# A change to a kernel

A Trainium2 kernel in Tile. Each change is traced through the code before it is run; then its result is given, and at the end why.

## The inputs

From the reference program:

~~~python
D_MODEL = 1024
BATCH = 1
SEQ = 1024
DEPTH = 1
CHUNK = 64
Q_BLOCK = 128
D_MIX = D_MODEL
DIFF_HEADS = 4
DIFF_QK_DIM = 64
DIFF_V_DIM = 2 * DIFF_QK_DIM
DIFF_WIDTH = DIFF_HEADS * DIFF_V_DIM
MLA_HEADS = 4
MLA_Q_RANK = 256
MLA_KV_RANK = 128
MLA_NOPE_DIM = 128
MLA_ROPE_DIM = 64
MLA_QK_DIM = MLA_NOPE_DIM + MLA_ROPE_DIM
MLA_V_DIM = 128
MLA_WIDTH = MLA_HEADS * MLA_V_DIM
ROPE_THETA = 10000.0
REL_BUCKETS = 32
REL_MAX_DIST = 128
RMS_EPS = 1e-6
NEG_INF = -1e30
COL_DIFF_Q = DIFF_HEADS * 2 * DIFF_QK_DIM
COL_DIFF_K = DIFF_HEADS * 2 * DIFF_QK_DIM
COL_DIFF_V = DIFF_WIDTH
COL_MLA_CQ = MLA_Q_RANK
COL_MLA_CKV = MLA_KV_RANK
COL_MLA_KR = MLA_ROPE_DIM
COL_GATE = D_MIX
IN_COLS = COL_DIFF_Q + COL_DIFF_K + COL_DIFF_V + COL_MLA_CQ + COL_MLA_CKV + COL_MLA_KR + COL_GATE
kernel_name = "hybrid_diffattn_mla_parallel_heads"
_drawn_inputs = setup_inputs
def setup_inputs(seed: int = 0) -> dict:
    key = jax.random.key(seed)
    ks = jax.random.split(key, 24)
    f32 = jnp.float32
    nrm = lambda k, shape, s: jax.random.normal(k, shape, f32) * s
    gain = lambda k, shape: 1.0 + 0.1 * jax.random.normal(k, shape, f32)
    x = jax.random.normal(ks[0], (BATCH, SEQ, D_MODEL), f32)
    c = jax.random.normal(ks[1], (BATCH, D_MODEL), f32)
    offset = jax.random.randint(ks[2], (BATCH, 1), 0, 1024, dtype=jnp.int32) * CHUNK
    positions = (offset + jnp.arange(SEQ, dtype=jnp.int32)[None, :]).astype(jnp.int32)
    return {
        "x": x,
        "c": c,
        "positions": positions,
        "rel_bias": nrm(ks[3], (REL_BUCKETS, DIFF_HEADS), 0.5),
        "ada_w": nrm(ks[4], (DEPTH, D_MODEL, 3 * D_MODEL), 0.5 * D_MODEL ** -0.5),
        "ada_b": nrm(ks[5], (DEPTH, 3 * D_MODEL), 0.02),
        "norm_g": gain(ks[6], (DEPTH, D_MODEL)),
        "w_in": nrm(ks[7], (DEPTH, D_MODEL, IN_COLS), D_MODEL ** -0.5),
        "diff_q_norm": gain(ks[8], (DEPTH, DIFF_QK_DIM)),
        "diff_k_norm": gain(ks[9], (DEPTH, DIFF_QK_DIM)),
        "diff_lambda": nrm(ks[10], (DEPTH, 4, DIFF_QK_DIM), 0.1),
        "diff_sub_norm": gain(ks[11], (DEPTH, DIFF_V_DIM)),
        "mla_q_a_norm": gain(ks[12], (DEPTH, MLA_Q_RANK)),
        "mla_kv_a_norm": gain(ks[13], (DEPTH, MLA_KV_RANK)),
        "w_uq": nrm(ks[14], (DEPTH, MLA_Q_RANK, MLA_HEADS * MLA_QK_DIM), MLA_Q_RANK ** -0.5),
        "w_uk": nrm(ks[15], (DEPTH, MLA_KV_RANK, MLA_HEADS * MLA_NOPE_DIM), MLA_KV_RANK ** -0.5),
        "w_uv": nrm(ks[16], (DEPTH, MLA_KV_RANK, MLA_HEADS * MLA_V_DIM), MLA_KV_RANK ** -0.5),
        "mla_q_norm": gain(ks[17], (DEPTH, MLA_QK_DIM)),
        "mla_k_norm": gain(ks[18], (DEPTH, MLA_QK_DIM)),
        "w_out": nrm(ks[19], (DEPTH, D_MIX, D_MODEL), D_MIX ** -0.5),
    }
def setup_inputs(seed=0):
    import zlib
    import numpy as np
    out = dict(_drawn_inputs(seed))
    spreads = {}
    factors = {'rel_bias': 3.541,
     'ada_b': 5.018,
     'norm_g': 4.028,
     'diff_q_norm': 8.0,
     'diff_k_norm': 8.0,
     'diff_lambda': 8.0,
     'diff_sub_norm': 4.566,
     'mla_q_a_norm': 8.0,
     'mla_kv_a_norm': 8.0,
     'w_uq': 4.119,
     'w_uk': 4.461,
     'mla_q_norm': 8.0,
     'mla_k_norm': 8.0}
    for name, (base, spread) in spreads.items():
        noise = np.random.default_rng([zlib.crc32(name.encode()), seed]).standard_normal(out[name].shape)
        drawn = base * np.exp(spread * noise) if base else spread * noise
        out[name] = __import__('jax').numpy.asarray(drawn.astype(out[name].dtype))
    for name, factor in factors.items():
        out[name] = (out[name] * factor).astype(out[name].dtype)
    return out
~~~

## The kernel

This version passes the check below. Parts that the changes do not touch are left out, as marked.

~~~python
import math
from contextlib import ExitStack
import concourse.bass as bass
import concourse.tile as tile
from concourse import mybir
from concourse.masks import make_identity
F32 = mybir.dt.float32
F32R = mybir.dt.float32r
I32 = mybir.dt.int32
AF = mybir.ActivationFunctionType
ALU = mybir.AluOpType
AX = mybir.AxisListType
PSUM = bass.MemoryType.PSUM
DRAM = bass.MemoryType.DRAM
P = 128
S = 1024
D = 1024
NT = S // P
KT = D // P
EPS = 1e-6
BIG = 1e30
MAGIC = 12582912.0
THRESH = (1, 2, 3, 4, 5, 6, 7, 8, 12, 16, 23, 32, 46, 64, 91)
LAM_INIT = 0.8 - 0.6 * math.exp(-0.3 * 0)
CQ, CKV, KR = 256, 128, 64
COL_DQ, COL_DK, COL_DV, COL_MLA, COL_G = 0, 512, 1024, 1536, 1984
INV_2PI_LIMBS = 6
W1 = 7
MID = 1
MID0 = 5
EARLY = 2
GEMVS = 2
BANKS = {"a": 2, "b": 3, "c": 2, "t": 1}
GMIN = -88.0
FIRST = "acactc"
FILL = (1, 1, 1, 1, 1, 1, 1, 1, 1, 1, 0, 0)
STAGES = {"st": 2, "mst": 3}
EVAC = 300
WRAW = 4
W_LONG, W_ALL = 4, 10
PARTIAL = 2
ORDER = (12, 13, 14, 16, 15, 17, 18, 19)
M0_LOAD = 10
BIAS_AT = (2, 4, 6, 7)
GAINS = 4
class Fused:
    def __init__(self, ctx, tc, ins, out, general, tagname, flag=None):
        self.flag = flag
        self.ctx, self.tc, self.nc = ctx, tc, tc.nc
        self.i, self.out = ins, out
        self.general = general
        self.pre = tagname
    def pool(self, ctx, name, bufs=1, **kw):
        return ctx.enter_context(self.tc.tile_pool(name=self.pre + name, bufs=bufs, **kw))
    def mm3(self, out, wh, wl, xh, xl, start, stop):
        t = self.nc.tensor
        t.matmul(out, wh, xh, start=start, stop=False)
        t.matmul(out, wh, xl, start=False, stop=False)
        t.matmul(out, wl, xh, start=False, stop=stop)
    def rstd(self, out, ss, scale, pool, tag="rs"):
        a, v = self.nc.scalar.activation, self.nc.vector
        n = out.shape[1]
        x = pool.tile([P, 8], F32, name="rsx", tag=f"{tag}vx", bufs=6)[:, :n]
        t = pool.tile([P, 8], F32, name="rst", tag=f"{tag}vt", bufs=6)[:, :n]
        a(t, ss, AF.Ln, bias=self.eps_t, scale=scale)
        a(t, t, AF.Exp, scale=-0.5)
        v.tensor_scalar(x, ss, -0.5 * scale, -0.5 * EPS, op0=ALU.mult, op1=ALU.add)
        if n == 1:
            v.scalar_tensor_tensor(x, t, x, t, op0=ALU.mult, op1=ALU.mult)
        else:
            v.tensor_tensor(x, x, t, op=ALU.mult)
            v.tensor_tensor(x, x, t, op=ALU.mult)
        v.scalar_tensor_tensor(out, x, 1.5, t, op0=ALU.add, op1=ALU.mult)
    def act_tables(self):
        self.tc.keep_in_program_order(self.nc.scalar.preload_act_table_set("natural_log_exp_and_others"))
    def constants(self):
        nc, i = self.nc, self.i
        c = self.c = self.pool(self.ctx, "const")
        self.eps_t = c.tile([P, 1], F32, name="eps_t")
        nc.vector.memset(self.eps_t, EPS)
        self.ones = c.tile([P, P], F32, name="ones")
        nc.vector.memset(self.ones, 1.0)
        self.ident = c.tile([P, P], F32, name="ident")
        make_identity(nc, self.ident)
        self.ident_r = c.tile([P, P], F32R, name="ident_r")
        nc.vector.tensor_copy(self.ident_r, self.ident)
    def load_rows(self, d, rows, srcs):
        r = 0
        for src in srcs:
            m = src.shape[1] // P
            d(rows[r : r + m], src.rearrange("o (k p) -> (o k) p", p=P))
            r += m
    def columns(self, out, rows):
        n = rows.shape[0]
        t = self.bank("t", "cols")
        self.nc.tensor.transpose(t[:, 0:n], rows, self.ident[0:n, 0:n])
        self.nc.vector.tensor_copy(out, t[:, 0:n])
    def scratch(self, tag):
        return self.tmp.tile([P, 512], F32, name="scr", tag=tag, bufs=STAGES[tag])
    def load_gains(self, t):
        i = self.i
        d = self.nc.sync.dma_start
        self.gains = t
        srcs = [i["mla_q_a_norm"], i["mla_kv_a_norm"], i["diff_sub_norm"], i["mla_q_norm"][:, 0:P], i["mla_k_norm"][:, 0:P]]
        self.load_rows(d, t[0:6, 768:896], srcs)
        for j, src in enumerate((i["diff_q_norm"], i["diff_k_norm"], i["mla_q_norm"][:, P:], i["mla_k_norm"][:, P:])):
            d(t[:, 64 * j : 64 * j + 64], src.to_broadcast([P, 64]))
        d(t[:, 256:512], i["diff_lambda"].rearrange("o f n -> o (f n)").to_broadcast([P, 256]))
    def gain_products(self):
        nc, c, t = self.nc, self.c, self.gains
        v = nc.vector
        self.gd = c.tile([P, 64], F32, name="gd")
        self.gm = c.tile([P, 64], F32, name="gm")
        cols = c.tile([P, 6], F32, name="cols2")
        self.mqa, self.mkva, self.gsub, self.gmc = cols[:, 0:2], cols[:, 2:3], cols[:, 3:4], cols[:, 4:5]
        self.nlam = c.tile([P, 1], F32, name="nlam")
        self.columns(cols, t[0:6, 768:896])
        for g, q, k, n in (
            (self.gd, t[:, 0:64], t[:, 64:128], 64),
            (self.gm, t[:, 128:192], t[:, 192:256], 192),
            (self.gmc, self.gmc, cols[:, 5:6], 192),
        ):
            v.scalar_tensor_tensor(g, q, -(float(n) ** -0.5), k, op0=ALU.mult, op1=ALU.mult)
        v.tensor_scalar(self.gsub, self.gsub, 1.0 - LAM_INIT, None, op0=ALU.mult)
        dl = t[:, 256:512].rearrange("p (a b n) -> p a b n", a=2, b=2)
        pr = t[:, 512:640].rearrange("p (a n) -> p a n", a=2)
        ls = t[:, 640:642]
        v.tensor_tensor(pr, dl[:, :, 0, :], dl[:, :, 1, :], op=ALU.mult)
        v.tensor_reduce(ls, pr, axis=AX.X, op=ALU.add)
        nc.scalar.activation(ls, ls, AF.Exp)
        v.tensor_tensor(self.nlam, ls[:, 1:2], ls[:, 0:1], op=ALU.subtract)
        v.tensor_scalar(self.nlam, self.nlam, -LAM_INIT, None, op0=ALU.add)
    def rope_tables(self):
        nc, i, c = self.nc, self.i, self.c
        v = nc.vector
        self.cc = self.tmp.tile([P, NT, 64], F32, name="cc")
        self.sc = self.tmp.tile([P, NT, 64], F32, name="sc")
        parts = [t[:, h * 256 : h * 256 + 256] for t in [self.scratch(tag) for tag in ("mst", "mst", "mst", "st")] for h in range(2)]
        raw = parts.pop()
        posi, posf, inv = raw[:, 0:NT].bitcast(I32), raw[:, NT : 2 * NT], raw[:, 2 * NT : 2 * NT + 32]
        nc.gpsimd.dma_start(posi, i["positions"].rearrange("o (t p) -> p (o t)", p=P))
        nc.gpsimd.dma_start(inv, i["cst"][:, 640:672])
        v.tensor_copy(posf, posi)
        buf = lambda: parts.pop().rearrange("p (t n) -> p t n", t=NT)
        ang = buf()
        v.tensor_tensor(
            ang, posf.unsqueeze(2).to_broadcast([P, NT, 32]),
            inv.unsqueeze(1).to_broadcast([P, NT, 32]), op=ALU.mult,
        )
        n = buf()
        stt = v.scalar_tensor_tensor
        def reduce_turns(t):
            v.tensor_scalar(n, t, MAGIC, None, op0=ALU.add)
            v.tensor_scalar(n, n, -MAGIC, None, op0=ALU.add)
            v.tensor_tensor(t, t, n, op=ALU.subtract)
        if not self.general:
            v.tensor_scalar(n, ang, 1.0 / (2.0 * math.pi), MAGIC, op0=ALU.mult, op1=ALU.add)
            v.tensor_scalar(n, n, -MAGIC, None, op0=ALU.add)
            p1 = 6.28125
            p2 = 507.0 * 2.0 ** -18
            p3 = 2.0 * math.pi - p1 - p2
            for p in (p1, p2, p3):
                stt(ang, n, -p, ang, op0=ALU.mult, op1=ALU.add)
        else:
            from decimal import Decimal, getcontext
            getcontext().prec = 60
            x = Decimal(1) / (2 * Decimal("3.14159265358979323846264338327950288419716939937510582097"))
            hi, lo, tot, f = buf(), buf(), buf(), buf()
            hi = hi.bitcast(F32R)
            v.tensor_copy(hi, ang)
            v.tensor_tensor(lo, ang, hi.bitcast(F32), op=ALU.subtract)
            limbs = []
            for j in range(1, INV_2PI_LIMBS + 1):
                x = x * 4096
                m = int(x)
                x -= m
                limbs.append(float(m) * 2.0 ** (-12 * j))
            first = True
            for limb in reversed(limbs):
                for part in (lo, hi.bitcast(F32)):
                    v.tensor_scalar(f, part, limb, None, op0=ALU.mult)
                    reduce_turns(f)
                    reduce_turns(f)
                    if first:
                        v.tensor_copy(tot, f)
                        first = False
                    else:
                        v.tensor_tensor(tot, tot, f, op=ALU.add)
                        reduce_turns(tot)
            v.tensor_scalar(ang, tot, 2.0 * math.pi, None, op0=ALU.mult)
            parts += [hi.bitcast(F32).rearrange("p t n -> p (t n)"), f.rearrange("p t n -> p (t n)")]
        y, sh, ch = n, buf(), buf()
        stt(y, ang, 0.25, ang, op0=ALU.mult, op1=ALU.mult)
        def series(out, first, last):
            v.tensor_scalar(out, y, (-1.0) ** (last // 2) / math.factorial(last), None, op0=ALU.mult)
            for d in range(last - 2, first, -2):
                stt(out, out, (-1.0) ** (d // 2) / math.factorial(d), y, op0=ALU.add, op1=ALU.mult)
        series(sh, 1, 13)
        stt(sh, sh, 1.0, ang, op0=ALU.add, op1=ALU.mult)
        series(ch, 0, 14)
        stt(ch, ch, 1.0, sh, op0=ALU.add, op1=ALU.mult)
        stt(sh, sh, -0.5, sh, op0=ALU.mult, op1=ALU.mult)
        for h in range(2):
            sl = slice(h * 32, h * 32 + 32)
            v.tensor_scalar(self.cc[:, :, sl], sh, 1.0, None, op0=ALU.add)
            v.tensor_scalar(self.sc[:, :, sl], ch, -1.0 if h == 0 else 1.0, None, op0=ALU.mult)
    def prologue(self):
        nc, i, c = self.nc, self.i, self.c
        v, a = nc.vector, nc.scalar
        xctx = ExitStack()
        self.hctx = ExitStack()
        self.rctx = ExitStack()
        spill = self.pool(self.rctx, "spill", space=DRAM)
        self.sg_d = spill.tile([8, P, S], F32, name="sg_d")
        self.gate_d = spill.tile([1, D], F32, name="gate_d")
        self.vec_d = spill.tile([4, 512], F32, name="vec_d")
        self.bias_d = spill.tile([2, 4, P, 256], F32, name="bias_d")
        self.md_d = spill.tile([2, 4, P, S], F32, name="md_d")
        self.dk_d, self.dq_d = (spill.tile([8, P, S], F32, name=f"d{n}_d") for n in "kq")
        self.mkp_d, self.mqp_d = (spill.tile([4, P, S], F32, name=f"mp{n}_d") for n in "kq")
        self.mk_d, self.mq_d = (spill.tile([4, P, S], F32, name=f"m{n}_d") for n in "kq")
        self.dv_d, self.mv_d = (spill.tile([4, P, NT, P], F32, name=f"{n}v_d") for n in "dm")
        hp = self.pool(self.hctx, "h")
        xp = self.pool(xctx, "x", side="right")
        self.hTh = hp.tile([P, KT, S], F32R, name="hTh")
        xT = [[hp.tile([P, 512], F32, name="xTk", tag="hl", bufs=2 * KT) for _ in range(KT)] for _ in range(2)]
        self.hTl = [[], []]
        self.wctx = ExitStack()
        self.wp = self.pool(self.wctx, "w")
        self.w2ctx = ExitStack()
        self.w2 = self.pool(self.w2ctx, "w2")
        self.wn = 0
        self.act_tables()
        ada = i["ada_w"][0].rearrange("(k p) n -> p k n", p=P)[:, :, 0 : 2 * D].rearrange("p k (h n) -> p k h n", h=2)
        x = i["x"][0].rearrange("(t p) n -> p t n", p=P)
        xs, adas = [], []
        unit = [], [], 448
        def load_x(s):
            xt = xp.tile([P, D], F32, name="xt", tag="xt", bufs=NT)
            nc.sync.dma_start(xt, x[:, s, :])
            xs.append(xt)
        def load_ada(k):
            t = xp.tile([P, KT, 2, P], F32, name="ada", tag="ada", bufs=4)
            for h in range(2):
                js = slice(4 * h, 4 * h + 4)
                for g in range(2):
                    nc.sync.dma_start(t[:, js, g, :], ada[:, js, g, k * P : k * P + P])
            adas.append(t)
        self.pctx = ExitStack()
        pt = self.pt = self.pool(self.pctx, "ps0", space=PSUM)
        cols = c.tile([P, 24], F32, name="cols")
        rows = [xp.tile([n, P], F32, name=f"rows{n}") for n in (KT, 3 * KT)]
# ... lines 253 to 255 left out
        sc = self.silu_c = c.tile([P, KT], F32, name="silu_c")
        def silu_columns():
            c_col = c.tile([P, KT], F32, name="c_col")
            self.columns(c_col, rows[0])
            a.activation(sc, c_col, AF.Exp, scale=-1.0)
            v.tensor_scalar(sc, sc, 1.0, None, op0=ALU.add)
            v.reciprocal(sc, sc)
            v.tensor_tensor(sc, sc, c_col, op=ALU.mult)
        ss = c.tile([P, NT], F32, name="ssx")
        rs = c.tile([P, NT], F32, name="rsx")
        self.ab = c.tile([P, KT, 2], F32, name="ab_mod")
        gs = {}
        def gemv_begin(k):
            g = gs[k] = xp.tile([P, 2, 2, P], F32, name="gemv", tag="gemv", bufs=GEMVS)
            part = xp.tile([P, 2, P], F32, name="part", tag="part", bufs=1)
            for j in range(KT // 2):
                t = part if j else g[:, 0]
                nc.gpsimd.tensor_scalar(t, adas[k][:, j], sc[:, j : j + 1], 0.0, op0=ALU.mult, op1=ALU.add)
                if j:
                    nc.gpsimd.tensor_tensor(g[:, 0], g[:, 0], t, op=ALU.add)
        def gemv(k, js=range(KT), half=False):
            ad = adas[k]
            if k not in gs:
                gs[k] = xp.tile([P, 2, 2, P], F32, name="gemv", tag="gemv", bufs=GEMVS)
# ... lines 280 to 288 left out
        def modulation(k):
            g = gs.pop(k)[:, 0]
            m = pt.tile([P, 512], F32, name="mod", tag="t", bufs=1)
            for h in range(2):
                nc.tensor.matmul(m[:, h : h + 1], g[:, h, :], self.ones[:, 0:1], start=True, stop=True)
            ab = self.ab[:, k, :]
            v.tensor_scalar(ab[:, 0:1], m[:, 1:2], adab[:, KT + k : KT + k + 1], 1.0, op0=ALU.add, op1=ALU.add)
            v.tensor_tensor(ab[:, 0:1], ab[:, 0:1], ng[:, k : k + 1], op=ALU.mult)
            v.tensor_tensor(ab[:, 1:2], m[:, 0:1], adab[:, k : k + 1], op=ALU.add)
        def normed(s):
            junk = xp.tile([P, D], F32, name="junk", tag="junk", bufs=1)
            a.activation(junk, xs[s], AF.Square, accum_out=ss[:, s : s + 1])
            self.rstd(rs[:, s : s + 1], ss[:, s : s + 1], 1.0 / D, c)
            nc.gpsimd.tensor_scalar(xs[s], xs[s], rs[:, s : s + 1], 0.0, op0=ALU.mult, op1=ALU.add)
        def bank_for(tag):
            return pt.tile([P, 512], F32, name="xT", tag=tag, bufs=BANKS[tag])
        def transposed(b, j, k, t):
            nc.tensor.transpose(t[:, j * P : j * P + P], xs[4 * b + j][:, k * P : k * P + P], self.ident)
        def copied(b, k, t, act=False):
            if act:
                a.copy(xT[b][k], t)
            else:
                v.tensor_copy(xT[b][k], t)
        def modulated(b, k):
            h32 = xp.tile([P, 512], F32, name="h32", tag="h32", bufs=3)
            sl = slice(512 * b, 512 * b + 512)
            a.activation(h32, xT[b][k], AF.Identity, bias=self.ab[:, k, 1:2], scale=self.ab[:, k, 0:1])
            a.copy(self.hTh[:, k, sl], h32)
            self.hTl[b].append(hp.tile([P, 512], F32R, name="hTl", tag="hl", bufs=2 * KT))
            nc.gpsimd.tensor_tensor(self.hTl[b][k], h32, self.hTh[:, k, sl].bitcast(F32), op=ALU.subtract)
        acc = {}
        def step(k, between, mid):
            n = unit[2]
            hi, lo = unit[0][k], unit[1][k]
            for s in range(W1):
                if k == 0:
                    tag = "aaccbbb"[s]
                    acc[s] = pt.tile([P, 512], F32, name="u1", tag=tag, bufs=BANKS[tag])
# ... lines 327 to 336 left out
        def bias_steps():
            tile = lambda: xp.tile([P, 512], F32, name="bias", tag="bias", bufs=4)
            flat = lambda t: t.rearrange("p (h n) -> p h n", h=2)
            rb, flip = (xp.tile([n, P], F32, name=f"{nm}") for nm, n in (("rb", 32), ("flip", P)))
# ... lines 341 to 368 left out
        def load(k):
            load_ada(k)
            raws[k] = self.fetch_rows(COL_MLA, k, 448)
# ... lines 372 to 375 left out
        E = mybir.EngineType
# ... lines 377 to 379 left out
        with self.tc.manual_schedule(engines={E.PE, E.DVE, E.Activation, E.Pool}):
# ... lines 381 to 398 left out
            self.load_gains(xp.tile([P, D], F32, name="gains", tag="junk", bufs=1))
# ... lines 400 to 428 left out
            for k in range(1, KT):
# ... lines 430 to 440 left out
                if k == GAINS:
                    self.gain_products()
                if k in BIAS_AT:
                    next(bias, None)
        xctx.close()
# ... lines 446 to 461 left out
    def bank(self, tag, name):
        return self.pt.tile([P, 512], F32, name=name, tag=tag, bufs=BANKS[tag])
    def fetch_rows(self, col, k, n):
        w = self.i["w_in"][0].rearrange("(k p) n -> p k n", p=P)
        raw = self.wp.tile([P, 512], F32, name="wraw", tag="wraw", bufs=WRAW)[:, :n]
        self.nc.sync.dma_start(raw, w[:, k, col : col + n])
        return raw
    def weight_pair(self):
        pool, bufs = (self.wp, W_LONG) if self.wn % W_ALL < W_LONG else (self.w2, W_ALL - W_LONG)
        self.wn += 1
        return [pool.tile([P, 512], F32R, name=f"w{x}", tag=f"w{x}", bufs=bufs) for x in "hl"]
    def split_rows(self, unit, raw, pool):
        nc = self.nc
        hi, lo, n = unit
        h, l = (t[:, :n] for t in self.weight_pair())
        nc.scalar.copy(h, raw)
        (nc.gpsimd if pool else nc.vector).tensor_tensor(l, raw, h.bitcast(F32), op=ALU.subtract)
        hi.append(h)
        lo.append(l)
    def load_unit(self, col, n):
        unit = [], [], n
        for k in range(KT):
            self.split_rows(unit, self.fetch_rows(col, k, n), k % 2)
        return unit
    def unit_mm(self, acc, s, k, unit):
        hi, lo, n = unit
        sl = slice(s * P, s * P + P)
        self.mm3(acc[:, :n], self.hTh[:, k, sl], self.hTl[s // 4][k][:, (s % 4) * P : (s % 4) * P + P], hi[k][:, :n], lo[k][:, :n], k == 0, k == KT - 1)
    def evac_qk(self, ps, s, dst, gain):
        nc, v, tmp = self.nc, self.nc.vector, self.tmp
        sq = tmp.tile([P, 512], F32, name="sq", tag="sq", bufs=2)
        nc.scalar.activation(sq, ps, AF.Square)
        ss = tmp.tile([P, 8], F32, name="ss", tag="ss", bufs=6)
        v.tensor_reduce(ss, sq.rearrange("p (g n) -> p g n", g=8), axis=AX.X, op=ALU.add)
        r = tmp.tile([P, 8], F32, name="r", tag="r", bufs=6)
        self.rstd(r, ss, 1.0 / 64, tmp)
        x = tmp.tile([P, 8, 64], F32, name="xn", tag="xn", bufs=2)
# ... lines 499 to 501 left out
        xx = tmp.tile([P, 8, 2, 64], F32R, name="xx", tag="xx", bufs=2)
        nc.scalar.copy(xx[:, :, 0], x)
        v.tensor_tensor(xx[:, :, 1], x, xx[:, :, 0].bitcast(F32), op=ALU.subtract)
        def transpose():
            for b in range(2):
                t = self.pt.tile([P, 4, P], F32R, name="kt", tag="t", bufs=1)
                for j in range(4):
                    nc.tensor.transpose(t[:, j, :], xx[:, 4 * b + j].rearrange("p x n -> p (x n)"), self.ident_r)
                self.spill(dst, 4 * b, s, t, a=b == 0)
        return transpose
    def spill(self, dst, h0, s, t, a=True, scale=None, tag="st"):
        nc = self.nc
        st = self.tmp.tile([P, 4, P], F32, name="st", tag=tag, bufs=STAGES[tag])
        src = t.bitcast(F32)
        if scale is not None:
            nc.scalar.activation(st, src, AF.Identity, scale=scale)
        elif a:
            nc.scalar.copy(st, src)
        else:
            nc.vector.tensor_copy(st, src)
        nc.sync.dma_start(dst[h0 : h0 + 4].rearrange("h p t -> p h t")[:, :, s * P : s * P + P], st)
    def evac_v(self, t, s, dst, a):
        st = self.tmp.tile([P, 512], F32, name="vst", tag="vst", bufs=2)
        if a:
            self.nc.scalar.copy(st, t)
        else:
            self.nc.vector.tensor_copy(st, t)
        self.nc.sync.dma_start(dst.rearrange("h p s n -> p h s n")[:, :, s, :], st.rearrange("p (h n) -> p h n", h=4))
    def mla_evac(self, t, s):
        lat = self.lat[s] = self.tmp.tile([P, 448], F32, name="lat", tag="lat", bufs=NT)
        if s % 2 == 0:
            self.nc.scalar.copy(lat, t[:, 0:448])
        else:
            self.nc.vector.tensor_copy(lat, t[:, 0:448])
    def mla_latent(self, s):
        v, a, tmp, lat = self.nc.vector, self.nc.scalar, self.tmp, self.lat[s]
        sq = tmp.tile([P, 512], F32, name="sq", tag="sq", bufs=2)
        ss = tmp.tile([P, 8], F32, name="ss", tag="ss", bufs=6)
        r = tmp.tile([P, 8], F32, name="r", tag="r", bufs=6)
        a.activation(sq[:, 0:CQ], lat[:, 0:CQ], AF.Square, accum_out=ss[:, 0:1])
        a.activation(sq[:, CQ:384], lat[:, CQ:384], AF.Square, accum_out=ss[:, 1:2])
        v.tensor_scalar(ss[:, 0:1], ss[:, 0:1], CKV / CQ, None, op0=ALU.mult)
        self.rstd(r[:, 0:2], ss[:, 0:2], 1.0 / CKV, tmp)
        v.tensor_scalar(lat[:, 0:CQ], lat[:, 0:CQ], r[:, 0:1], None, op0=ALU.mult)
        v.tensor_scalar(lat[:, CQ:384], lat[:, CQ:384], r[:, 1:2], None, op0=ALU.mult)
    def mla_weights(self):
        nc, v, a, i, tmp = self.nc, self.nc.vector, self.nc.scalar, self.i, self.tmp
        def load(src, n, g, nm):
            hi = tmp.tile([P, n], F32R, name=f"{nm}h")
            lo = tmp.tile([P, n], F32R, name=f"{nm}l")
            w = n if n <= 512 else n // 2
            for c0 in range(0, n, w):
                sl = slice(c0, c0 + w)
                raw = self.wp.tile([P, 512], F32, name="wraw", tag="wraw", bufs=WRAW)[:, :w]
                nc.sync.dma_start(raw, src[:, sl])
                a.activation(hi[:, sl], raw, AF.Identity, scale=g)
                v.scalar_tensor_tensor(lo[:, sl], raw, g, hi[:, sl].bitcast(F32), op0=ALU.mult, op1=ALU.subtract)
            return hi, lo
# ... lines 560 to 563 left out
    def rope(self, out, src, nh, s):
        g = self.nc.gpsimd
        t = self.tmp.tile([P, 4, 64], F32, name="rt", tag="rt", bufs=1)[:, :nh, :]
        bc = lambda x: x.unsqueeze(1).to_broadcast([P, nh, x.shape[-1]])
        g.tensor_tensor(t[:, :, 0:32], src[:, :, 32:64], bc(self.sc[:, s, 0:32]), op=ALU.mult)
        g.tensor_tensor(t[:, :, 32:64], src[:, :, 0:32], bc(self.sc[:, s, 32:64]), op=ALU.mult)
        g.tensor_tensor(out, src, bc(self.cc[:, s, :]), op=ALU.mult)
        g.tensor_tensor(out, out, t, op=ALU.add)
    def split(self, hi, lo, src):
        g = self.nc.gpsimd
        g.tensor_scalar(hi, src, 1.0, 0.0, op0=ALU.mult, op1=ALU.add)
        g.tensor_tensor(lo, src, hi.bitcast(F32), op=ALU.subtract)
    def mla_tile(self, s):
        nc, v, a, tmp, pt = self.nc, self.nc.vector, self.nc.scalar, self.tmp, self.pt
        lat = self.lat.pop(s)
        kpe = tmp.tile([P, 1, 64], F32, name="kpe", tag="kpe", bufs=1)
        self.rope(kpe, lat[:, 384:448].unsqueeze(1), 1, s)
        kps = tmp.tile([P, 1], F32, name="kps", tag="kps", bufs=4)
        sq = tmp.tile([P, 512], F32, name="sq", tag="msq", bufs=2)
        a.activation(sq[:, 0:64], kpe[:, 0, :], AF.Square, accum_out=kps)
        nc.gpsimd.tensor_tensor(kpe[:, 0, :], kpe[:, 0, :], self.gm, op=ALU.mult)
        t = pt.tile([P, 3, P], F32, name="ct", tag="b", bufs=3)
        for j in range(3):
            nc.tensor.transpose(t[:, j, :], lat[:, j * P : j * P + P], self.ident)
        ch = tmp.tile([P, 3, P], F32R, name="ch", tag="ch", bufs=1)
        cl = tmp.tile([P, 3, P], F32R, name="cl", tag="cl", bufs=1)
# ... lines 590 to 592 left out
        kn = pt.tile([P, 4, P], F32, name="kn", tag="b", bufs=3)
        self.mm3(kn.rearrange("p h n -> p (h n)"), ch[:, 2], cl[:, 2], *self.wk, True, True)
        ksq = tmp.tile([P, 4, P], F32, name="ksq", tag="msq", bufs=2)
        a.activation(ksq, kn, AF.Square)
        kss = tmp.tile([P, 4], F32, name="kss", tag="kss", bufs=4)
        v.tensor_reduce(kss, ksq, axis=AX.X, op=ALU.add)
        v.tensor_scalar(kss, kss, kps[:, 0:1], None, op0=ALU.add)
        kr = tmp.tile([P, 4], F32, name="krs", tag="krs", bufs=4)
        self.rstd(kr, kss, 1.0 / 192, tmp, "mrs")
        kf = tmp.tile([P, 4, P], F32, name="kf", tag="kf", bufs=1)
        v.tensor_tensor(kf, kn, kr.unsqueeze(2).to_broadcast([P, 4, P]), op=ALU.mult)
        kp = tmp.tile([P, 4, 64], F32, name="kp", tag="kp", bufs=1)
# ... lines 605 to 607 left out
        kk = tmp.tile([P, 4, 2, 64], F32R, name="kk", tag="kk", bufs=1)
        self.split(kk[:, :, 0], kk[:, :, 1], kp)
        vv = pt.tile([P, 512], F32, name="vv", tag="b", bufs=3)
        self.mm3(vv, ch[:, 2], cl[:, 2], *self.wv, True, True)
        self.evac_v(vv, s, self.mv_d, True)
        qn = tmp.tile([P, 4, P], F32, name="qn", tag="qn", bufs=1)
        qp = tmp.tile([P, 4, 64], F32, name="qp", tag="qp", bufs=1)
        for b in range(2):
            qq = pt.tile([P, 2, 192], F32, name="qu", tag="b", bufs=3)
# ... lines 617 to 620 left out
            qsq = tmp.tile([P, 2, 192], F32, name="qsq", tag="msq", bufs=2)
            a.activation(qsq, qq, AF.Square)
            qss = tmp.tile([P, 2], F32, name="qss", tag="qss", bufs=4)
            v.tensor_reduce(qss, qsq, axis=AX.X, op=ALU.add)
            qr = tmp.tile([P, 2], F32, name="qrs", tag="qrs", bufs=4)
# ... lines 626 to 630 left out
        qk = tmp.tile([P, 4, 2, 64], F32R, name="qk", tag="qk", bufs=1)
        self.split(qk[:, :, 0], qk[:, :, 1], qp)
        yield
        for dst, src, gain in ((self.mk_d, kf, self.gmc[:, 0:1]), (self.mq_d, qn, None)):
            t = pt.tile([P, 4, P], F32, name="kqt", tag="b", bufs=3)
# ... lines 636 to 639 left out
        for dst, src in ((self.mkp_d, kk), (self.mqp_d, qk)):
            t = pt.tile([P, 4, P], F32R, name="kqp", tag="b", bufs=3)
# ... lines 642 to 679 left out
    def gate_weights(self, h):
# ... lines 681 to 684 left out
        for b in range(2):
            raw = self.wp.tile([P, 4, P], F32, name="wraw", tag="wraw", bufs=WRAW)
# ... lines 687 to 693 left out
    def gate_tile(self, unit, h, q, tag):
# ... lines 695 to 700 left out
        st = self.wp.tile([P, 512], F32, name="sgt", tag="wraw", bufs=WRAW)
# ... lines 702 to 707 left out
    def output_gate(self):
# ... lines 709 to 711 left out
        for q in range(2):
            cs = slice(2 * D + q * 512, 2 * D + q * 512 + 512)
            g = self.tmp.tile([P, 512], F32, name="gsum", tag="gsum", bufs=2)
# ... lines 715 to 717 left out
            for k in range(KT):
                t = self.wp.tile([P, 512], F32, name="adag", tag="wraw", bufs=WRAW)
# ... lines 720 to 729 left out
    def attention_setup(self):
        nc, v, a, i = self.nc, self.nc.vector, self.nc.scalar, self.i
        dp = self.dp
        if self.general:
            return
        mf = dp.tile([P, 256], F32, name="mf", tag="sqd", bufs=2)
        v.memset(mf, 0.0)
        v.memset(mf[0:64, 192:256], BIG)
        self.mask = self.ap.tile([P, 256], F32R, name="mask")
        v.tensor_copy(self.mask, mf)
    def load_split(self, src, hi, lo, pool=None, eng=None):
        pool, tag = (pool, "oraw") if pool else (self.m0, "raw")
        raw = pool.tile([P, 512], F32, name="raw", tag=tag, bufs=2)
        self.nc.sync.dma_start(raw, src)
        self.nc.scalar.copy(hi, raw)
        (eng or self.nc.gpsimd).tensor_tensor(lo, raw, hi.bitcast(F32), op=ALU.subtract)
    def load_v(self, pool, tag, src):
        n = src.shape[1]
        vh, vl = (pool.tile([P, n, P], F32R, name=f"v{x}", tag=tag, bufs=2) for x in "hl")
        for q in range(n // 4):
            part = lambda t: t[:, 4 * q : 4 * q + 4].rearrange("p s n -> p (s n)")
            self.load_split(part(src), part(vh), part(vl))
        return [(vh[:, j], vl[:, j]) for j in range(n)]
    def diff_operands(self, h):
# ... lines 754 to 756 left out
        if not self.general:
            b = dp.tile([P, 2, 256], F32, name="bias", tag="bias", bufs=2)
# ... lines 759 to 762 left out
        for half in range(2):
            q = dp.tile([P, 2, 2, 512], F32, name=f"dq{half}", tag="dq", bufs=2)
# ... lines 765 to 767 left out
            if half == 0:
                for c in range(2):
                    k = dp.tile([P, S], F32, name=f"dk{c}", tag="dk", bufs=4)
# ... lines 771 to 773 left out
    def mla_operands(self, h, half):
# ... lines 775 to 777 left out
        kh, kl = (pool.tile([P, 512], F32R, name=f"mk{x}", tag="mk", bufs=3) for x in "hl")
        kp = pool.tile([P, 512], F32, name="mkp", tag="mk", bufs=3)
        q = pool.tile([P, 2, 512], F32R, name="mq", tag="mq", bufs=2)
        qp = pool.tile([P, 2, 512], F32, name="mqp", tag="mq", bufs=2)
# ... lines 782 to 788 left out
    def mla_values(self, h, half):
        return self.load_v(self.mp if half else self.m0, "mv", self.mv_d[h][:, 4 * half : 4 * half + 4])
# ... lines 791 to 820 left out
    def ptile(self, c, pr, klen):
        if self.general:
            t = self.dp.tile([P, S], F32, name=f"p{c}", tag=f"p{c}", bufs=2 - c)
        elif c:
            t = self.dp.tile([P, S], F32, name="p1", tag="p1", bufs=2)
        else:
            t = self.dp.tile([P, (pr % 2 + 3) * 256], F32, name="p0", tag=f"p0_{pr % 2}", bufs=2)
        return t[:, :klen]
    def mla_ptile(self, pr, klen):
        if self.general:
            t = self.mp.tile([P, S], F32, name="p0", tag="p0", bufs=2)
        else:
            t = (self.mp if pr > 1 else self.m0).tile([P, (pr + 1) * 256], F32, name="p0", tag=f"p0_{pr}", bufs=2)
        return t[:, :klen]
    def general_tile(self, row, i, pool):
        if not self.general:
            return None
        t = pool.tile([P, S], F32, name="gt", tag="gt", bufs=1)
        self.nc.sync.dma_start(t, self.gen_d[row, i])
        return t
    def transpose_probs(self, pr, ptiles):
# ... lines 842 to 844 left out
        for b in range(nkb // 2):
# ... lines 846 to 852 left out
            else:
                order = [(2 * b, 0), (2 * b, 1), (2 * b + 1, 0), (2 * b + 1, 1)]
                h = self.ap.tile([P, 512], F32R, name="pTh", tag="pTh", bufs=3)
                l = self.ap.tile([P, 512], F32R, name="pTl", tag="pTl", bufs=3)
# ... lines 857 to 865 left out
    def av(self, pT, vals):
        acc = self.bank("c", "acc")
        n = len(pT)
        for j in range(n):
            ph, pl = pT[j]
            self.mm3(acc[:, 0:256], *vals[j], ph, pl, j == 0, j == n - 1)
        return acc[:, 0:256]
    def diff_probs(self, opnd, h, pr):
# ... lines 874 to 876 left out
        for j in range(2):
            i = 2 * pr + j
            klen = S if self.general else (i + 1) * P
            mx = ap.tile([P, 2], F32, name="mx", tag="mx", bufs=6)
            sm = ap.tile([P, 2], F32, name="sm", tag="sm", bufs=6)
# ... lines 882 to 895 left out
    def diff_out(self, vv, h, pr, ptiles):
        pT = self.transpose_probs(pr, ptiles)
        acc = self.av(pT, vv)
        o = self.dp.tile([P, 256], F32, name="o", tag="o", bufs=2)
        self.nc.scalar.copy(o, acc)
        sq = self.dp.tile([P, 256], F32, name="sqd", tag="sqd", bufs=2)
        self.nc.scalar.activation(sq, o, AF.Square)
        return lambda: self.diff_norm(h, pr, o, sq)
    def diff_norm(self, h, pr, o, sq):
        nc, v, a = self.nc, self.nc.vector, self.nc.scalar
        sl = slice(pr * 256, pr * 256 + 256)
        sg = self.dp.tile([P, 256], F32, name="sgs", tag="sgs", bufs=1)
# ... lines 908 to 918 left out
    def mla_probs(self, opnd, h, pr):
        nc, v, ap = self.nc, self.nc.vector, self.ap
        ptiles = []
        for j in range(2):
            i = 2 * pr + j
            klen = S if self.general else (i + 1) * P
            mx = ap.tile([P, 2], F32, name="mx", tag="mx", bufs=6)
            sm = ap.tile([P, 2], F32, name="sm", tag="sm", bufs=6)
            sl = slice(i % 4 * P, i % 4 * P + P)
            q, qp = opnd[i // 4][3:]
            def passes(c0, w):
                kh, kl, kp = (t[:, c0 % 512 : c0 % 512 + w] for t in opnd[c0 // 512][:3])
                return [(q[:, 0, sl], kh), (q[:, 0, sl], kl), (q[:, 1, sl], kh), (qp[:, 0, sl], kp), (qp[:, 1, sl], kp)]
# ... lines 932 to 938 left out
    def mla_out(self, vv, h, pr, ptiles):
        pT = self.transpose_probs(pr, ptiles)
        acc = self.av(pT, vv)
        sl = slice(pr * 256, pr * 256 + 256)
        self.nc.vector.tensor_tensor(self.sg[h][:, sl], acc, self.sg[h][:, sl], op=ALU.mult)
    def mixing(self):
# ... lines 945 to 951 left out
        zf = dp.tile([P, 256], F32, name="zf", tag="sqd", bufs=2)[:, 0:P]
        v.memset(zf, 0.0)
        self.last = tuple(ap.tile([P, 512], F32R, name=f"last{x}") for x in "hl")
# ... lines 955 to 964 left out
        def gate(tag="t", after=None):
            h, q = gates.pop(0)
            if q == 0 and h < 7:
                units[h + 1] = self.gate_weights(h + 1)
            with ExitStack() as c:
                if after is not None:
                    c.enter_context(self.tc.issue_after(after.ins))
                self.gate_tile(units[h], h, q, tag)
        def load_sg(h):
            self.sg[h] = (rp if h else mp).tile([P, S], F32, name=f"sg{h}")
            nc.sync.dma_start(self.sg[h], self.sg_d[4 + h])
        def pair(pool, tag, n, bufs):
            return tuple(pool.tile([P, n], F32R, name=f"{tag}{x}", tag=tag, bufs=bufs) for x in "hl")
        def load_wout(j, q):
            wo[j, q] = pair(mp, "wo", 512, 16)
            self.load_split(i["w_out"][0][j * P : j * P + P, q * 512 : q * 512 + 512], *wo[j, q], pool=mp)
        def products(acc, s, q, heads, first, last, cols=slice(0, 512)):
            sl = slice(s * P, s * P + P)
            for j in heads:
                (oh, ol), (wh, wl) = mixed[j], wo[j, q]
                self.mm3(acc[:, cols], oh[:, sl], ol[:, sl], wh[:, cols], wl[:, cols], j == first, j == last)
        def partial():
            if todo:
                s, q = todo.pop(0)
                acc = self.bank("t", "o")
                products(acc, s, q, range(4), 0, 3)
                sl = slice(q * 512, q * 512 + 512)
                res[s, q] = rp.tile([P, 512], F32, name=f"res{s}{q}")
                v.tensor_tensor(res[s, q], acc, og[:, sl], op=ALU.mult)
        def add_input(s, q):
            t = self.m0.tile([P, 512], F32, name="x", tag="raw", bufs=2)
            nc.sync.dma_start(t, x[:, s, q * 512 : q * 512 + 512])
            nc.gpsimd.tensor_tensor(res[s, q], res[s, q], t, op=ALU.add)
        def finish(acc, s, q, cols=slice(0, 512)):
            sl = slice(q * 512 + cols.start, q * 512 + cols.stop)
            t = rp.tile([P, 512], F32, name="yt", tag="yt", bufs=2)[:, cols]
            r = res[s, q][:, cols]
            v.tensor_tensor(t, acc[:, cols], og[:, sl], op=ALU.mult)
            v.tensor_tensor(r, t, r, op=ALU.add)
            nc.sync.dma_start(y[:, s, sl], r)
        def split_mixed(h, sl):
            hi, lo = mixed[4 + h]
            a.copy(hi[:, sl], self.sg[h][:, sl])
            v.tensor_tensor(lo[:, sl], self.sg[h][:, sl], hi[:, sl].bitcast(F32), op=ALU.subtract)
# ... lines 1009 to 1015 left out
        for n in range(len(steps) + 2):
# ... lines 1017 to 1032 left out
            if n == 0:
                for tag in FIRST:
                    gate(tag)
                if self.flag is not None:
                    position_flag(nc, i, self.flag, dp.tile([P, 512], F32, name="pos", tag="p1", bufs=2), self.bank("c", "pf"), self.ones)
            if n == 15:
                og = mp.tile([P, D], F32, name="gate")
# ... lines 1040 to 1043 left out
            if norm is not None:
                norm()
                norm = None
                if n > last_d and all(p[0] == "m" for p in pending) and "r" not in vals:
# ... lines 1048 to 1050 left out
                    for j in range(4):
                        mixed[j] = []
                        for m in range(2):
                            t = rp.tile([P, S], F32, name="mixd", tag="mix", bufs=8)
# ... lines 1055 to 1107 left out
    def general_tiles(self):
# ... lines 1109 to 1111 left out
        self.gen_d = dp.tile([5, NT, P, S], F32, name="gen_d")
        with ExitStack() as ctx:
            tp = self.pool(ctx, "gen")
            pos = i["positions"]
            ki = tp.tile([P, S], I32, name="ki")
            nc.sync.dma_start(ki, pos.to_broadcast([P, S]))
            qi = tp.tile([P, NT], I32, name="qi")
            nc.sync.dma_start(qi, pos.rearrange("o (t p) -> p (o t)", p=P))
            rb = tp.tile([P, P], F32, name="rb")
            nc.sync.dma_start(rb, i["rel_bias"].rearrange("b h -> (b h)").unsqueeze(0).to_broadcast([P, P]))
            def limbs(src, shape, nm):
                out = []
                for j, (sh, msk) in enumerate(((12, None), (None, 4095), (6, 63))):
                    t = tp.tile(shape, I32, name=f"{nm}t", tag=f"{nm}t")
# ... lines 1126 to 1131 left out
                    f = tp.tile(shape, F32, name=f"{nm}{j}")
# ... lines 1133 to 1137 left out
            for t in range(NT):
                dh = tp.tile([P, S], F32, name="dh", tag="dh", bufs=2)
                rel = tp.tile([P, S], F32, name="rel", tag="rel", bufs=2)
                v.tensor_scalar(dh, kh, qh[:, t : t + 1], None, op0=ALU.subtract)
                v.tensor_scalar(rel, kc, qc[:, t : t + 1], None, op0=ALU.subtract)
                mask = tp.tile([P, S], F32, name="mask", tag="mask", bufs=2)
# ... lines 1144 to 1148 left out
                n = tp.tile([P, S], F32, name="n", tag="n", bufs=2)
                v.scalar_tensor_tensor(n, rel, -1.0, rel, op0=ALU.mult, op1=ALU.max)
                bk = tp.tile([P, S], F32, name="bk", tag="bk", bufs=2)
# ... lines 1152 to 1154 left out
                for h in range(4):
                    b = tp.tile([P, S], F32, name="b", tag="b", bufs=2)
                    for k in range(32):
                        if k == 16:
                            continue
                        one = tp.tile([P, S], F32, name="one", tag="one", bufs=2)
# ... lines 1161 to 1166 left out
    def run(self):
        self.constants()
        if self.general:
            self.general_tiles()
        self.prologue()
        self.projections()
        self.mixing()
# ... lines 1174 to 1176 left out
    def part(n, dtype=F32):
        nonlocal used
        used += n
        return tile[:, used - n : used].bitcast(dtype)
# ... lines 1181 to 1209 left out
def hybrid_layer(tc, ins, out, mode="both"):
    with ExitStack() as ctx:
        nc = tc.nc
        flag = ctx.enter_context(tc.tile_pool(name="flag", bufs=1)).tile([1, 1], I32, name="flag") if mode == "both" else None
# ... lines 1214 to 1224 left out
_INS = [
# ... lines 1226 to 1228 left out
def _constants():
    import numpy as np
    cst = np.zeros((P, 704), np.float32)
    for j in range(511):
        rel = j - 255
        n = abs(rel)
        b = sum(n >= t for t in THRESH) + (16 if rel > 0 else 0)
        cst[b, j] -= 1.0
        cst[15, j] += 1.0
    cst[np.arange(P), 512 + P - 1 - np.arange(P)] = 1.0
    cst[:, 640:672] = (10000.0 ** (-np.arange(32) / 32.0)).astype(np.float32)
    return cst
def kernel(**inputs):
# ... lines 1242 to 1246 left out
    for name in _INS:
        a = _np.ascontiguousarray(inputs[name])
        arrays[f"in_{name}_dram"] = a
        args[name] = nc.dram_tensor(f"in_{name}_dram", a.shape, mybir.dt.from_np(a.dtype), kind="ExternalInput").ap()
    a = _constants()
    arrays["in_cst_dram"] = a
    args["cst"] = nc.dram_tensor("in_cst_dram", a.shape, F32, kind="ExternalInput").ap()
    out = nc.dram_tensor("out_0_dram", (1, S, D), F32, kind="ExternalOutput").ap()
# ... lines 1255 to 1259 left out
~~~

## The check

Each version is built for the chip and then run in the instruction-level simulator with its race detector on. The run must end, and the outputs must be finite and agree with the reference within bounds. A version can fail by a data race, a semaphore race, a deadlock, NaN or inf, wrong values, a read of memory that it has not written, or a refusal by the build. The simulator fills memory that was never written with NaN and refuses most reads of bytes that still belong to an earlier tile. Tile gives a tile its slot at its first write; tiles of one tag take their slots in the order in which the code first writes them, while other ready work may be reordered; a deadlock over slots is found when the kernel is built.

## Change 1, to the kernel above

~~~diff
--- before.py
+++ after.py
@@ -41,7 +41,7 @@
 PARTIAL = 2
 ORDER = (12, 13, 14, 16, 15, 17, 18, 19)
 M0_LOAD = 10
-BIAS_AT = (2, 4, 6, 7)
+BIAS_AT = (0, 2, 5, 6)
 GAINS = 4
 class Fused:
     def __init__(self, ctx, tc, ins, out, general, tagname, flag=None):
~~~

### Trace

1. The diff has one hunk: `BIAS_AT` goes from (2, 4, 6, 7) to (0, 2, 5, 6). It changes when the generator made from `bias_steps` is advanced. Buffers of that generator that are visible include xp tag "bias" (bufs=4), tiles `rb` and `flip`, and the DRAM tile `bias_d` [2, 4, P, 256]. No shape, tag, bufs or index expression changes.

2. The printed reader is `if k in BIAS_AT: next(bias, None)`, inside `for k in range(1, KT)`. KT = D // P = 8, so k takes 1 to 7. Before, k=1 gives none, k=2 the first advance, k=4 the second, k=6 the third, k=7 the fourth: four advances. After, k=1 gives none, k=2 the first, k=5 the second, k=6 the third, and k=7 none. The entry 0 is never met by this loop, so three advances remain.

3. Could something else consume entry 0? The k=0 work sits before the loop, in lines 400 to 428, which are left out. A test against `BIAS_AT` there would restore the fourth advance. No printed line shows one, and none is assumed. Likewise, lines 446 to 461 after `xctx.close()` could drain the generator. However, its tiles come from `xp`, which is closed at that point, so draining it there would use a closed pool. A drain between the loop and the close is not printed: line 445 is directly `xctx.close()`.

4. Does the fourth advance carry work? The body of `bias_steps` (341 to 368) is left out, so its yield count cannot be read. The call has a default of None, so an advance that ends the generator is tolerated. That fits a last segment that returns, as well as a surplus call. The passing constant has four entries. If the body has three yields, three advances run only its first three segments and the fourth never runs. If it has two or fewer, the loss is harmless. This is open, but four entries point to four segments.

5. Who needs the result? `self.bias_d` is allocated in DRAM pool "spill" in `prologue`. In the non-general variant `diff_operands` allocates `b = dp.tile([P, 2, 256], F32, name="bias", tag="bias", bufs=2)`, a shape that matches a slice for one head of `bias_d`. The load line (759 to 762) is left out. In the non-general variant no other printed line produces a per-head bias table, and `rb` and `flip` are tiles of the prologue generator. A missing final segment therefore leaves part of `bias_d` unwritten while heads 0 to 3 are all processed later.

6. Would the missing part show as an ordering problem? A DMA that reads a range with no writer has nothing to wait for, so it is neither a deadlock nor a race. The bytes are the NaN fill of never-written memory. `bias_d` is one tile, and earlier segments may have written some of it.

7. Does moving the remaining advances harm anything? The second moves from k=4 to k=5, and the third stays at 6. `gain_products` runs at k == GAINS = 4, before `if k in BIAS_AT` in the same trip. Formerly the second advance followed it at once; now it follows one trip later. `gain_products` uses bank tag "t" through `columns`, which is a whole transpose and copy, so the single "t" buffer is released by `tensor_copy(out, t[:, 0:n])`. `modulation` likewise reads its "t" tile to completion within its own lines. The gains tile is tag "junk", not "bias". Advances stay at trip ends, so no printed half-open tile of tag "t" is crossed.

8. Space: no tile size or bufs changes, and the "bias" tag keeps 4 slots. The engine legality of each instruction is unchanged, since no operand changes.

9. Is the general variant affected? It builds masks and biases in `general_tiles` through `gen_d`, so it does not depend on the prologue steps as far as printed. The non-general path is the one exposed to the loss.

10. Weighing: the certain fact is that one of the four loop advances disappears, because 0 is outside `range(1, KT)`. The likely consequence is that the last bias segment is never emitted, so part of `bias_d` is never written and its load for attention reads NaN fill. The same fault could be named by the NaN it spreads, but the read is met first. The pass case rests on an unseen handler for k=0 or a surplus fourth advance. The forecast is a read of never-written memory.

Verdict before the run: it reads memory that it has not written, or goes out of bounds (chance of passing: 30 in 100).

### Result

The version produced NaN or inf.

~~~text
NonfiniteError: bias_d_78 has 65536 nan elements, 100%
~~~

## Trying a fix

Step 2 found the lost advance, because 0 lies outside `range(1, KT)`. The message's 65536 elements of `bias_d` equal 128 × 2 × 256, the size of tile `b` in `diff_operands`, likely the read of one head. A fourth reachable entry must replace the 0; 1 is nearest.

~~~diff
--- before.py
+++ after.py
@@ -42,5 +42,5 @@
 ORDER = (12, 13, 14, 16, 15, 17, 18, 19)
 M0_LOAD = 10
-BIAS_AT = (0, 2, 5, 6)
+BIAS_AT = (1, 2, 5, 6)
 GAINS = 4
 class Fused:
~~~

Trips 1, 2, 5 and 6 now give four advances, as many as the passing kernel, and the early first advance is kept. No tile or slot count changes. The new risk is that trips 1 and 2 advance back to back, while banks or "bias" slots may be held by left-out lines. Trips 6 and 7 were equally adjacent in the passing kernel, so the risk looks small. Chance of passing: 88 in 100.

The patched version passed the check.

The run confirms that four reachable advances cure the fault, and that back-to-back advances at trips 1 and 2 build and run in the simulator; the patched version was not run on a chip. The patch adds no ordering of its own. It keeps 2, 5 and 6 and gives up only the entry 0, which the printed loop never meets. In change 1 as run the first advance of the loop came at trip 2, as in the passing kernel, so the patch makes that advance early rather than keeps it so. That the part read is one head was a guess at left-out lines, marked as likely.

## Why change 1 failed

The deciding rule comes from the code: in the printed lines, membership in `BIAS_AT` is tested only for k from 1 to 7, so an entry outside that range gives no advance. That never-written memory holds NaN comes from the check's text. The original (2, 4, 6, 7) was protected because all four entries lie inside the range.

A chip would likely be harmed too: the code would load whatever bytes that DRAM held as attention bias. Not run.

The trace in hindsight. By mechanism the trace was right, but the check reported the fault as NaN, not as the read that the trace forecast. Step 2 decided it.

Step 10 is false in its forecast of the class, a read of never-written memory: the message is `NonfiniteError`. It names `bias_d` itself, and not a tensor that the NaN spread into, so the place that step 10 named fits.

Steps 4 and 5 rested on left-out lines: the number of yields and the load from `bias_d` were inferred from four entries and a matching tile shape. The two runs together settle that the fourth advance carries needed work, and that no unseen line makes up for the lost one, the doubts of steps 3 and 4. The count in the message, a quarter of the 262144 elements of `bias_d`, agrees with step 5; its 100% is then likely the share of the part that was read. The patched version's pass shows that advances at trips 1, 2, 5 and 6 do no harm in the simulator, in line with step 7 for the advances at 5 and 6.

To carry over. When a tuple of trip numbers drives a generator through `next(gen, None)`, count the entries that the loop's range really meets: each entry outside it is an advance lost without a message. If segments are left after the last advance, they never run, and what only they would have stored stays unwritten.
